# A change to a kernel

A Trainium2 kernel in raw Bass. Each change is traced through the code before it is run; then its result is given, and at the end why.

## The inputs

From the reference program:

~~~python
D_MODEL = 1024
BATCH = 1
SEQ = 256
DEPTH = 2
CHUNK = 64
HEAD_DIM = 64
A_HEADS = 8
A_WIDTH = A_HEADS * HEAD_DIM
A_LEFT_CHUNKS = 8
A_BAND = (A_LEFT_CHUNKS + 1) * CHUNK
REL_CLIP = 256
POOL_WINDOWS = (2, 4, 8, 16)
POOL_GROUPS = 4
POOL_GROUP_DIM = 128
B_WIDTH = POOL_GROUPS * POOL_GROUP_DIM
C_HEADS = 4
C_QK_WIDTH = C_HEADS * 2 * HEAD_DIM
C_V_DIM = 2 * HEAD_DIM
C_WIDTH = C_HEADS * C_V_DIM
Q_BLOCK = 128
ROPE_THETA = 500000.0
ROPE_DIM = HEAD_DIM // 4
N_BRANCH = 3
IN_SIZES = [A_WIDTH] * 3 + [B_WIDTH] + [C_QK_WIDTH] * 2 + [C_WIDTH] + [D_MODEL] * N_BRANCH
D_IN = sum(IN_SIZES)
N_EXPERTS = 64
TOP_K = 8
N_GROUPS = 8
TOPK_GROUPS = 4
EXPERT_DIM = 256
ROUTED_SCALE = 2.5
DISPATCH_BLOCK = 128
DN_ALPHA = (2 * DEPTH) ** 0.25
DN_BETA = (8 * DEPTH) ** -0.25
LN_EPS = 1e-5
RMS_EPS = 1e-5
kernel_name = "hybrid_chunk_causal_moe_trunk"
_drawn_inputs = setup_inputs
def setup_inputs(seed: int = 0) -> dict:
    key = jax.random.key(seed)
    ks = jax.random.split(key, 24)
    L, D, E, F = DEPTH, D_MODEL, N_EXPERTS, EXPERT_DIM
    def nrm(k, shape, scale):
        return jax.random.normal(k, shape, jnp.float32) * scale
    return {
        "x": nrm(ks[0], (BATCH, SEQ, D), 1.0),
        "w_in": nrm(ks[1], (L, D, D_IN), D ** -0.5),
        "rel_bias": nrm(ks[2], (L, A_HEADS, 2 * REL_CLIP + 1), 0.2),
        "pool_w": nrm(ks[3], (L, POOL_GROUPS, POOL_GROUP_DIM, POOL_GROUP_DIM), POOL_GROUP_DIM ** -0.5),
        "pool_scale": 1.0 + nrm(ks[4], (L, B_WIDTH), 0.05),
        "lambda_q1": nrm(ks[5], (L, HEAD_DIM), 0.1),
        "lambda_k1": nrm(ks[6], (L, HEAD_DIM), 0.1),
        "lambda_q2": nrm(ks[7], (L, HEAD_DIM), 0.1),
        "lambda_k2": nrm(ks[8], (L, HEAD_DIM), 0.1),
        "subln_g": 1.0 + nrm(ks[9], (L, C_V_DIM), 0.05),
        "w_branch_a": nrm(ks[10], (L, A_WIDTH, D), A_WIDTH ** -0.5),
        "w_branch_b": nrm(ks[11], (L, B_WIDTH, D), B_WIDTH ** -0.5),
        "w_branch_c": nrm(ks[12], (L, C_WIDTH, D), C_WIDTH ** -0.5),
        "w_out": nrm(ks[13], (L, D, D), D ** -0.5 * DN_BETA),
        "ln1_g": 1.0 + nrm(ks[14], (L, D), 0.05),
        "ln1_b": nrm(ks[15], (L, D), 0.02),
        "router_w": nrm(ks[16], (L, D, E), D ** -0.5),
        "router_bias": nrm(ks[17], (L, E), 0.01),
        "expert_w_gate_up": nrm(ks[18], (L, E, D, 2 * F), D ** -0.5),
        "expert_w_down": nrm(ks[19], (L, E, F, D), F ** -0.5 * DN_BETA),
        "shared_w_gate_up": nrm(ks[20], (L, D, 2 * F), D ** -0.5),
        "shared_w_down": nrm(ks[21], (L, F, D), F ** -0.5 * DN_BETA),
        "ln2_g": 1.0 + nrm(ks[22], (L, D), 0.05),
        "ln2_b": nrm(ks[23], (L, D), 0.02),
    }
def setup_inputs(seed=0):
    import zlib
    import numpy as np
    out = dict(_drawn_inputs(seed))
    spreads = {}
    factors = {}
    for name, (base, spread) in spreads.items():
        noise = np.random.default_rng([zlib.crc32(name.encode()), seed]).standard_normal(out[name].shape)
        drawn = base * np.exp(spread * noise) if base else spread * noise
        out[name] = __import__('jax').numpy.asarray(drawn.astype(out[name].dtype))
    for name, factor in factors.items():
        out[name] = (out[name] * factor).astype(out[name].dtype)
    return out
~~~

## The kernel

This version passes the check below. Parts that the changes do not touch are left out, as marked.

~~~python
from contextlib import ExitStack
import concourse.bass as bass
from concourse import mybir
F32 = mybir.dt.float32
F32R = mybir.dt.float32r
BF16 = mybir.dt.bfloat16
I32 = mybir.dt.int32
ALU = mybir.AluOpType
ACT = mybir.ActivationFunctionType
AX = mybir.AxisListType.X
P = 128
D = 1024
KD = D // P
S = 256
TT = S // P
L = 2
CHUNK = 64
WIDTH = 512
KW = WIDTH // P
NE = 64
PAIRS = NE // 2
FE = 256
KF = FE // P
SLOTS = 64
ROUNDS = S // SLOTS
# ... lines 26 to 28 left out
ALPHA = (2 * L) ** 0.25
# ... lines 30 to 33 left out
POOL_WINDOWS = (2, 4, 8, 16)
ROPE_THETA = 500000.0
# ... lines 36 to 49 stand in the diff
def unit(i):
    return i // 4, (i % 4) // 2, i % 2
def plan():
# ... lines 53 to 64 stand in the diff
    for u in range(2 * len(Z_BLOCKS)):
        tasks.append(("z", u, 0))
# ... lines 67 to 72 left out
INDEX = {task: n for n, task in enumerate(PLAN)}
RING = 4
LAST_OF_BLOCK = {}
for _n, (_kind, _b) in enumerate(BLOCKS):
    if _kind == "branch":
# ... lines 78 to 82 left out
def build(nc, x, w_in, rel_bias, pool_w, pool_scale, lambda_q1, lambda_k1, lambda_q2, lambda_k2, subln_g,
# ... lines 84 to 86 left out
    with ExitStack() as ctx:
        def sb(name, shape, dt=F32):
            return ctx.enter_context(nc.sbuf_tensor(name, shape, dt))
        def sem(name):
            return ctx.enter_context(nc.semaphore(name))
        ring_w = sb("ring_w", [P, 2, 4096])
        x_tok = sb("x_tok", [P, TT, D])
        cst = sb("cst", [P, CONST_COLS])
        ln_gb = sb("ln_gb", [P, 2, D])
        pool_w_sb = sb("pool_w_sb", [P, L, KW, P])
        pool_s_sb = sb("pool_s_sb", [P, L, KW])
        subln_sb = sb("subln_sb", [P, L])
        router_sb = sb("router_sb", [P, L, KD, NE])
        rbias_sb = sb("rbias_sb", [P, L, NE])
        before_b = sb("before_b", [P, P], BF16)
        ones_b = sb("ones_b", [P, P], BF16)
        eps = sb("eps", [P, 2])
# ... lines 104 to 108 left out
        stats = sb("stats", [P, 2, 6])
        mean_var = sb("mean_var", [P, TT, 2])
        std = sb("std", [P, TT])
        rstd = sb("rstd", [P, TT])
# ... lines 113 to 124 left out
        KB = 1024
# ... lines 126 to 131 left out
        x_hi = place("x_hi", 0, [P, KD, S], F32R)
        x_lo = place("x_lo", 8 * KB, [P, KD, S], F32R)
        x_t = place("x_t", 0, [P, KD, S])
# ... lines 135 to 144 left out
        def view(at, *shape, dt=F32):
# ... lines 146 to 148 left out
            words = size if dt == F32 else size // 2
# ... lines 150 to 178 left out
        sig = view(0, KD, S)
        merged = view(3072, KD, S)
        squares, rms = view(7168, KW, S), view(8192, KW, S)
        lam_in = view(12288, L, 4, CHUNK)
# ... lines 183 to 186 left out
        bank_gather, bank_h, bank_y, bank_t = banks[4:8]
        def const(name):
# ... lines 189 to 195 stand in the diff
        block_in = [sem("block_in0"), sem("block_in1")]
        gu_in = [sem("gu_in0"), sem("gu_in1")]
# ... lines 198 to 201 left out
        setup_done = sem("setup_done")
        setup_pool = sem("setup_pool")
        x_hi_ready = sem("x_hi_ready")
# ... lines 205 to 219 left out
        h_ready = sem("h_ready")
        var_ready = sem("var_ready")
        std_ready = sem("std_ready")
        ln_done = sem("ln_done")
# ... lines 224 to 227 left out
        shared_down = sem("shared_down")
# ... lines 229 to 239 left out
        y_done = sem("y_done")
        y_ready = sem("y_ready")
        acc_done = sem("acc_done")
# ... lines 243 to 254 left out
        def free(ins, l, task):
            ins.then_inc(bank_free[at(l, task)[1]], 1)
        def rounds_of(eng, l):
# ... lines 258 to 277 stand in the diff
                bl = l if before >= 0 else l - 1
                before %= NB
                if bl >= 0:
                    if BLOCKS[before][0] == "z":
                        sp.wait_ge(w_lo_ready, ZU * bl + 2 * BLOCKS[before][1] + 2)
# ... lines 283 to 295 stand in the diff
                elif kind == "out":
                    dst = ring_w[:, slot, :].rearrange("p (k n) -> p k n", k=KD)
                    src = w_out[l, :, 512 * b:512 * b + 512].rearrange("(k p) n -> p k n", p=P)
                elif kind == "shared_up":
                    dst = ring_w[:, slot, :]
                    src = shared_w_gate_up[l].rearrange("(p k) n -> p (k n)", k=KD)
                else:
                    dst = ring_w[:, slot, 0:KF * D].rearrange("p (k n) -> p k n", k=KF)
                    src = shared_w_down[l].rearrange("(k p) n -> p k n", p=P)
                sp.dma_start(dst, src).then_inc(block_in[slot], 16)
            def load_pair(l, slot, pair):
                sp.dma_start(gu[slot], expert_w_gate_up[l, bass.ds(2 * pair, 2)]
                             .rearrange("e (p k) n -> p e k n", k=KD)).then_inc(gu_in[slot], 16)
            def load_down(l, slot, pair):
                sp.dma_start(dn[slot], expert_w_down[l, bass.ds(2 * pair, 2)]
                             .rearrange("e (p k) n -> p e k n", k=KF)).then_inc(dn_in[slot], 16)
            start = 0
            for l in range(L):
# ... lines 314 to 316 left out
                    load_block(l, n)
# ... lines 318 to 324 stand in the diff
                load_down(l, 1, 1)
                rounds = rounds_of(sp, l)
                with sp.Fori(0, rounds * HALVES - 1) as i:
                    done = 2 * (i + start)
                    pair = 2 * ((i + 1) & (HALVES - 1))
                    for slot in range(2):
                        sp.wait_ge(up_done, done + slot + 1)
                        sp.sem_inc(loads_cleared, 1)
                        load_pair(l, slot, pair + slot)
                        sp.wait_ge(y_done, 2 * (done + slot) + 2)
                        sp.sem_inc(loads_cleared, 1)
                        load_down(l, slot, pair + slot)
                start = start + rounds * HALVES
            for t in range(TT):
                sp.wait_ge(ln_done, TT * (2 * L - 1) + t + 1)
                sp.dma_start(out[0, P * t:P * t + P, :], x_tok[:, t, :]).then_inc(out_done, 16)
            sp.wait_ge(out_done, 16 * TT)
        @block.gpsimd
        def _(pool):
            pool.memset(slot_of[:, :, ROUNDS * NE:], -1.0).then_inc(setup_pool, 1)
            pool.memset(gate_of[:, :, ROUNDS * NE:], 0.0).then_inc(setup_pool, 1)
            def split_low(l, u):
                pool.wait_ge(w_hi_ready, ZU * l + u + 1)
                pool.tensor_tensor(w_lo[u % WBUFS][:], z_chunk(u), w_hi[u % WBUFS][:].bitcast(F32),
                                   ALU.subtract).then_inc(w_lo_ready, 1)
            for l in range(L):
# ... lines 351 to 354 left out
                for task in PLAN:
# ... lines 356 to 361 left out
                    branch, qt, _ = unit(i)
                    W = P * (qt + 1)
# ... lines 364 to 366 left out
                    ins = pool.tensor_tensor(p, p, scale, ALU.mult)
                    if branch == 0:
                        ins.then_inc(probs_ready, 1)
                    else:
                        ins.then_inc(scaled, 1)
                        pool.wait_ge(scaled, l * 4 + i - 3)
                        pool.tensor_tensor(p[:, 0::2, :], p[:, 0::2, :], p[:, 1::2, :], ALU.add).then_inc(probs_ready, 1)
                for t in range(TT):
                    for n in range(2):
                        k = 3 * TT * l + 3 * t + n
                        pool.wait_ge(part_ready, k + 1)
                        src = x_tok[:, t, :].rearrange("p (q k) -> p k q", k=KD) if n == 0 else rest[t]
                        if n:
                            pool.wait_ge(rest_ready, 2 * TT * l + 2 * t + n)
                        pool.tensor_tensor(rest[t], src, parts[n][:, t], ALU.subtract).then_inc(rest_ready, 1)
# ... lines 382 to 386 left out
        def _(act):
            def load_ln(l, which):
                g, b = ((ln1_g, ln1_b), (ln2_g, ln2_b))[which]
                act.dma_start(ln_gb[:, 0, :], g[l].partition_broadcast(P)).then_inc(ln_in, 16)
                act.dma_start(ln_gb[:, 1, :], b[l].partition_broadcast(P)).then_inc(ln_in, 16)
            def load_bias(l):
                head = 2 * REL_CLIP + 1
# ... lines 394 to 434 stand in the diff
                        two = b[:].rearrange("p (c n) -> p c n", c=2)
                        if name in ("ga", "gb", "gc"):
                            v = (i - 14) % 4
                            if name != "ga":
                                wait_evac(act, l, ("branch", 0 if name == "gb" else 1, v))
                            ins = nc.scalar.activation(sig[:, 2 * v:2 * v + 2, :], two, ACT.Sigmoid)
                        elif name in ("va", "vc"):
                            ins = nc.scalar.copy((va if name == "va" else vc)[:, :, S * half:S * half + S], two)
                        else:
                            dst = {"qa": qa_t, "ka": ka_t, "qc": qc_t, "kc": kc_t, "ub": ub_t}[name]
                            ins = nc.scalar.copy(dst[:, 2 * half:2 * half + 2, :], two)
                        free(ins, l, task)
                        if i + WBUFS < ZU:
# ... lines 448 to 456 left out
                    elif kind == "turn":
                        wait_task(act, l, task)
                        branch, qt, _ = unit(i)
                        s0 = 2 * j if branch == 0 else 0
                        free(nc.scalar.copy(probs_t[:, s0:s0 + 2, 0:qt + 1, :],
                                            b[:, 0:2 * (qt + 1) * P].rearrange("p (m k n) -> p m k n", m=2, k=qt + 1)),
                             l, task)
                    elif kind == "rms":
                        wait_task(act, l, task)
                        free(nc.scalar.activation(rms[:, 2 * i:2 * i + 2, :], b[:].rearrange("p (c n) -> p c n", c=2),
                                                  ACT.Sqrt, bias=eps[:, 1:2], scale=1.0 / P), l, task)
                    elif kind == "router":
                        wait_task(act, l, task)
                        free(nc.scalar.activation(score[:], b[:, 0:TT * NE].rearrange("p (t e) -> p t e", t=TT),
                                                  ACT.Exp, scale=-1.0), l, task)
                    elif kind == "shared" and i == 0:
# ... lines 473 to 479 stand in the diff
                for t in range(TT):
                    for n in range(3):
                        src = x_tok[:, t, :].rearrange("p (q k) -> p k q", k=KD) if n == 0 else rest[t]
                        if n:
                            act.wait_ge(rest_ready, 2 * TT * l + 2 * t + n)
                        nc.scalar.copy(parts[n][:, t], src).then_inc(part_ready, 1)
                def gather_out(n, half):
                    act.wait_ge(gathered, 2 * (n + l) + half + 1)
                    nc.scalar.copy(xe_t[:, 4 * half:4 * half + 4, :],
# ... lines 489 to 492 left out
                with act.Fori(0, rounds * HALVES) as i:
                    for u in range(2):
                        n = 2 * (i + start) + u
                        act.wait_ge(up_done, n + 1)
                        nc.scalar.activation(silu_g, bank_h[:, 0:FE], ACT.Silu).then_inc(silu_ready, 1)
# ... lines 498 to 510 stand in the diff
            def step(ins):
                ins.then_inc(dve_step, 1)
                steps[0] += 1
# ... lines 514 to 520 stand in the diff
            v.memset(eps[:, 1:2], RMS_EPS).then_inc(setup_done, 1)
            def lambdas():
                dve.wait_ge(small_in, 16 * 9 * L)
                for l in range(L):
                    step(v.tensor_tensor(lam_in[:, l, 0::2, :], lam_in[:, l, 0::2, :], lam_in[:, l, 1::2, :], ALU.mult))
                    step(v.tensor_scalar(subln_sb[:, l:l + 1], subln_sb[:, l:l + 1], 1.0 - lambda_init[l], None, ALU.mult))
                settle()
                for l in range(L):
                    ins = v.tensor_reduce(lam_sum[:, l, :], lam_in[:, l, 0::2, :], AX, ALU.add)
                    if l < L - 1:
# ... lines 531 to 533 left out
                step(v.tensor_tensor(nlam[:], lam_sum[:, :, 1], lam_sum[:, :, 0], ALU.subtract))
                settle()
                for l in range(L):
                    step(v.tensor_scalar(nlam[:, l:l + 1], nlam[:, l:l + 1], -lambda_init[l], None, ALU.add))
            def norm(l, which):
# ... lines 539 to 566 stand in the diff
                dve.wait_ge(rope_ready, 4 * (l + 1))
                src, dst, other = ub_t, mixed, pooled
                for level in range(4):
                    n = 1 << level
                    g = slice(level, KW)
                    step(v.tensor_tensor(dst[:, g, n:], src[:, g, n:], src[:, g, :S - n], ALU.add))
                    step(v.tensor_copy(dst[:, g, 0:n], src[:, g, 0:n]))
                    settle()
                    src, dst, other = dst, other, dst
                for g, w in enumerate(POOL_WINDOWS):
# ... lines 577 to 580 left out
                for g, w in enumerate(POOL_WINDOWS):
                    s = (mixed, pooled)[g % 2]
                    ins = v.scalar_tensor_tensor(out=mixed[:, g, :], in0=s[:, g, :], scalar=1.0 / w, in1=ub_t[:, g, :],
# ... lines 584 to 661 left out
            def slots(n, l, col):
                iota = const("iota").unsqueeze(1).unsqueeze(1).to_broadcast([P, TT, 2, SLOTS])
                rank = slot_of[:, :, bass.ds(col, 2)].unsqueeze(3).to_broadcast([P, TT, 2, SLOTS])
                gate = gate_of[:, :, bass.ds(col, 2)].unsqueeze(3).to_broadcast([P, TT, 2, SLOTS])
# ... lines 666 to 668 left out
                v.tensor_tensor(hot, rank, iota, ALU.is_equal).then_inc(s_ready, 1)
                dve.wait_ge(s_ready, n + l + 1)
                v.tensor_tensor(gates.rearrange("p t (e c) -> p t e c", e=2), hot, gate, ALU.mult).then_inc(sg_ready, 1)
            start = 0
            for l in range(L):
                for task in PLAN:
                    kind, i, j = task
                    b = bank(l, task)
# ... lines 677 to 689 stand in the diff
                        wait_task(dve, l, task)
                        if i >= 2:
                            wait_task(dve, l, ("turn", i - 2, 1 if unit(i - 2)[0] == 0 else 0))
                        if branch == 0:
# ... lines 694 to 696 left out
                            add = bias_rev[:, m:m + 3:2, 0:W][:, :, ::-1]
                        else:
                            add = const("mask")[:, S - W:S].unsqueeze(1).to_broadcast([P, 2, W])
                        free(v.scalar_tensor_tensor(out=probs[i % 2][:, j::2, 0:W],
# ... lines 701 to 716 left out
                    elif kind == "pv":
                        branch, qt, g = unit(i)
# ... lines 719 to 721 left out
                        if i == 7:
                            for k in range(4, 8):
                                wait_evac(dve, l, ("pv", k, 0))
                            v.tensor_tensor(squares, yc_t, yc_t, ALU.mult).then_inc(squares_ready, 1)
                    elif kind == "rope":
# ... lines 727 to 732 left out
                        free(v.tensor_tensor(turned, pair, const("sin").unsqueeze(1).to_broadcast([P, 2, S]), ALU.mult),
                             l, task)
                        step(v.tensor_tensor(plain, raw, const("cos").unsqueeze(1).to_broadcast([P, 2, S]), ALU.mult))
                        settle()
                        wait_evac(dve, l, task)
                        v.tensor_tensor(raw, plain, turned, ALU.add).then_inc(rope_ready, 1)
# ... lines 739 to 745 left out
                    elif kind == "rms":
# ... lines 747 to 750 left out
                        v.scalar_tensor_tensor(out=y, in0=y, scalar=subln_sb[:, l:l + 1], in1=r, op0=ALU.mult,
                                               op1=ALU.mult).then_inc(yc_ready, 1)
                    elif kind == "branch":
# ... lines 754 to 760 left out
                        else:
                            add = pooled[:, 2 * (j % 2):2 * (j % 2) + 2, :]
                            if i == 2 and j >= 2:
                                dve.wait_ge(merged_ready, 4 * l + j - 1)
                            free(v.tensor_tensor(add, pair, s, ALU.mult), l, task)
                            wait_evac(dve, l, task)
                            if i == 1:
                                wait_evac(dve, l, ("branch", 0, j))
                            ins = v.tensor_tensor(m, m, add, ALU.add)
# ... lines 770 to 772 left out
                                ins.then_inc(merged_ready, 1)
                    elif kind == "shared" and i == 1:
# ... lines 775 to 781 stand in the diff
                    if task == ("router", 0, 0):
# ... lines 783 to 788 left out
                with dve.Fori(0, rounds * HALVES) as i:
                    for u in range(2):
                        n = 2 * (i + start) + u
                        dve.wait_ge(silu_ready, n + 1)
                        v.tensor_tensor(hid, silu_g, bank_h[:, FE:2 * FE], ALU.mult).then_inc(hid_ready, 1)
# ... lines 794 to 798 left out
                        for h in range(2):
                            dve.wait_ge(y_done, 2 * n + h + 1)
                            v.tensor_copy(y_sb[:, 512 * h:512 * h + 512], bank_y[:]).then_inc(y_ready, 1)
                start = start + rounds * HALVES
                norm(l, 1)
# ... lines 804 to 810 stand in the diff
                    pe.wait_ge(bank_free[b], uses)
            def block_ready(l, n):
# ... lines 813 to 816 left out
            for l in range(L):
                for task in PLAN:
                    kind, i, j = task
                    if task == ("xt", 1, 0):
                        pe.wait_ge(merged_ready, 4 * (l + 1))
                        for t in range(TT):
                            for h in range(2):
                                n = BLOCK_OF["out", h]
                                if t == 0:
                                    block_ready(l, n)
# ... lines 827 to 833 stand in the diff
                        wait_evac(pe, l, ("shared", 1, 0))
# ... lines 835 to 840 left out
                        ins.then_inc(shared_down, 1)
# ... lines 842 to 858 stand in the diff
                                wait_evac(pe, l, ("xt", 0, g))
                        pe.wait_ge(w_lo_ready, ZU * l + i + 1)
                        hi, lo = w_hi[i % WBUFS], w_lo[i % WBUFS]
                        by_token = Z_BLOCKS[i // 2][0] in ("va", "vc")
                        for c in range(2):
                            cols = slice(P * c, P * c + P)
                            for k in range(KD):
                                for a, w in ((0, 0), (0, 1), (1, 0)):
                                    wk, xk = (hi, lo)[a][:, k, :], (x_hi, x_lo)[w][:, k, :]
                                    if by_token:
                                        lhs, rhs = (x_hi, x_lo)[a][:, k, cols], (hi, lo)[w][:, k, :]
# ... lines 870 to 873 left out
                    elif kind == "scores":
                        branch, qt, g = unit(i)
                        W = P * (qt + 1)
# ... lines 877 to 885 left out
                    elif kind == "turn":
                        branch, qt, g = unit(i)
# ... lines 888 to 893 left out
                    elif kind == "pv":
                        branch, qt, g = unit(i)
                        for k in range(2 if branch == 0 else 1):
                            wait_evac(pe, l, ("turn", i, k))
                        if i in (0, 4):
                            first = 4 if branch == 0 else 10
                            wait_evac(pe, l, ("z", first, 0))
                            wait_evac(pe, l, ("z", first + 1, 0))
                        for m in range(4 if branch == 0 else 2):
                            for kt in range(qt + 1):
                                if branch == 0:
# ... lines 905 to 908 left out
                                    val = vc[:, kt, P * (2 * g + m):P * (2 * g + m) + P]
# ... lines 910 to 915 stand in the diff
                    elif kind == "pool":
                        pe.wait_ge(mixed_ready, l + 1)
                        if l == 0:
                            pe.wait_ge(small_in, 16 * 9 * L)
                        for c in range(2):
                            g = 2 * i + c
                            ins = mm(b[:, S * c:S * c + S], pool_w_sb[:, l, g, :], mixed[:, g, :], start=True, stop=True)
                    elif kind == "rms":
# ... lines 924 to 926 left out
                    elif kind == "branch":
                        n = BLOCK_OF["branch", i]
                        if j == 0:
                            block_ready(l, n)
                            if i == 0:
                                for k in range(4):
                                    wait_evac(pe, l, ("pv", k, 0))
# ... lines 934 to 944 left out
                    elif kind == "router":
                        for g in range(4):
                            wait_evac(pe, l, ("xt", 1, g))
                        for t in range(TT):
                            for k in range(KD):
                                ins = mm(b[:, NE * t:NE * t + NE], x_t[:, k, P * t:P * t + P], router_sb[:, l, k, :],
                                         start=(k == 0), stop=(k == KD - 1))
                    elif kind == "shared":
                        n = BLOCK_OF["shared_up", 0]
                        if i == 0:
                            block_ready(l, n)
                        for c in range(2):
                            col = FE * i + P * c
                            for k in range(KD):
                                ins = mm(b[:, S * c:S * c + S], slot_of_block(n, KD)[:, k, col:col + P], x_t[:, k, :],
# ... lines 960 to 965 stand in the diff
                        mm(b[:, 2 * NE:3 * NE], ones_b[:], sel_b[:, 0, :], start=True, stop=False)
                        ins = mm(b[:, 2 * NE:3 * NE], ones_b[:], sel_b[:, 1, :], start=False, stop=True)
                    ins.then_inc(bank_ready, 1)
                def gather(n, half):
                    for c in range(4):
                        k = 4 * half + c
                        for t in range(TT):
                            for part in range(3):
# ... lines 974 to 984 stand in the diff
                pe.wait_ge(part_ready, 3 * TT * (l + 1))
# ... lines 986 to 989 left out
                with pe.Fori(0, rounds * HALVES) as i:
                    for u in range(2):
                        n = 2 * (i + start) + u
                        pe.wait_ge(gu_in[u], 16 * (i + start) + 16)
                        for k in range(KD):
# ... lines 995 to 1015 left out
                        for h in range(2):
                            if h:
                                pe.wait_ge(y_ready, 2 * (n + l) + 3)
                            for k in range(KF):
                                for e in range(2):
                                    ins = mm(bank_y[SLOTS * e:SLOTS * e + SLOTS, :],
                                             hid_t[:, k, SLOTS * e:SLOTS * e + SLOTS],
                                             dn[u][:, e, k, 512 * h:512 * h + 512], start=(k == 0), stop=(k == KF - 1))
                            ins.then_inc(y_done, 1)
# ... lines 1025 to 1027 left out
                                pe.wait_ge(xe_ready, 2 * (n + 1 + l) + 1)
                            gather(n + 1, h)
# ... lines 1030 to 1038 stand in the diff
    c = np.zeros((P, CONST_COLS), np.float32)
    def put(name, value):
# ... lines 1041 to 1043 left out
    half = ROPE_DIM // 2
    inv = np.float32(ROPE_THETA) ** (-np.arange(0, ROPE_DIM, 2, dtype=np.float32) / np.float32(ROPE_DIM))
    ang = np.arange(S, dtype=np.float32)[:, None] * inv[None, :].astype(np.float32)
    cos, sin = np.ones((P, S), np.float32), np.zeros((P, S), np.float32)
    rotate = np.zeros((P, P), np.float32)
    for base in (0, CHUNK):
        for n in range(half):
# ... lines 1051 to 1058 left out
    mask = np.zeros((P, S), np.float32)
# ... lines 1060 to 1091 left out
~~~

## The check

Each version is built for the chip and then run in the instruction-level simulator with its race detector on. The run must end, and the outputs must be finite and agree with the reference within bounds. A version can fail by a data race, a semaphore race, a deadlock, NaN or inf, wrong values, a read of memory that it has not written, or a refusal by the build. The simulator fills memory that was never written with NaN and refuses most reads of bytes that still belong to an earlier tile.

## Change 1, to the kernel above

~~~diff
--- before.py
+++ after.py
@@ -36,14 +36,14 @@
 ROPE_DIM = 16
 CONST = {}
 CONST_COLS = 0
-for _name, _width in (("cos", S), ("sin", S), ("ident", P), ("rotate", P), ("mask", S), ("iota", SLOTS),
+for _name, _width in (("ident", P), ("cos", S), ("sin", S), ("rotate", P), ("mask", S), ("iota", SLOTS),
                       ("earlier", GROUPS * GROUPS), ("before", P), ("ones", P), ("ramp", 4 * 16)):
     CONST[_name] = (CONST_COLS, CONST_COLS + _width)
     CONST_COLS += _width
 Z_BLOCKS = [("qa", 0), ("ka", 512), ("va", 1024), ("qc", 2048), ("kc", 2560), ("vc", 3072), ("ub", 1536),
             ("ga", 3584), ("ga", 4096), ("gb", 4608), ("gb", 5120), ("gc", 5632), ("gc", 6144)]
-BLOCKS = ([("z", b) for b in range(9)] + [("branch", 0)] + [("z", 9), ("z", 10), ("branch", 1)]
-          + [("z", 11), ("z", 12), ("branch", 2), ("out", 0), ("out", 1), ("shared_up", 0), ("shared_down", 0)])
+BLOCKS = ([("z", b) for b in range(10)] + [("branch", 0), ("z", 10), ("z", 11), ("branch", 1), ("z", 12),
+          ("branch", 2), ("out", 0), ("out", 1), ("shared_up", 0), ("shared_down", 0)])
 NB = len(BLOCKS)
 WBUFS = 3
 UNITS = 8
@@ -53,12 +53,12 @@
     sc = lambda i: [("scores", i, 0), ("scores", i, 1)]
     tr = lambda i: [("turn", i, j) for j in range(2 if unit(i)[0] == 0 else 1)]
     after = {
-        6: sc(0), 7: tr(0) + sc(1), 8: [("pv", 0, 0)] + tr(1) + sc(2) + [("rope", 0, 0), ("rope", 0, 1)],
-        9: [("pv", 1, 0)] + tr(2) + sc(3), 10: [("pv", 2, 0)] + tr(3) + [("rope", 1, 0), ("rope", 1, 1)],
-        11: [("pv", 3, 0)], 12: sc(4), 13: tr(4) + sc(5), 14: [("pv", 4, 0)] + tr(5) + sc(6),
-        15: [("pv", 5, 0)] + tr(6) + sc(7) + [("pool", 0, 0), ("pool", 1, 0)],
-        16: [("pv", 6, 0)] + tr(7), 17: [("pv", 7, 0)] + [("branch", 0, j) for j in range(4)],
-        18: [("rms", 0, 0), ("rms", 1, 0)],
+        4: sc(0), 5: sc(1), 6: tr(0) + sc(2), 7: [("pv", 0, 0)] + tr(1) + sc(3),
+        8: [("pv", 1, 0)] + tr(2) + [("rope", 0, 0), ("rope", 0, 1)], 9: [("pv", 2, 0)] + tr(3),
+        10: [("pv", 3, 0), ("rope", 1, 0), ("rope", 1, 1)], 11: sc(4), 12: sc(5), 13: tr(4) + sc(6),
+        14: [("pv", 4, 0)] + tr(5) + sc(7), 15: [("pv", 5, 0)] + tr(6), 16: [("pv", 6, 0)] + tr(7),
+        17: [("pv", 7, 0)] + [("branch", 0, j) for j in range(4)], 18: [("pool", 0, 0), ("pool", 1, 0)],
+        19: [("rms", 0, 0), ("rms", 1, 0)],
         21: [("branch", 1, j) for j in range(4)], 25: [("branch", 2, j) for j in range(4)],
     }
     tasks = [("xt", 0, g) for g in range(4)]
@@ -189,7 +189,9 @@
             a, b = CONST[name]
             return cst[:, a:b]
         ident = const("ident")
-        x_in = sem("x_in")
+        x_in = [sem(f"x_in{t}") for t in range(TT)]
+        const_in = sem("const_in")
+        first_in = sem("first_in")
         small_in = sem("small_in")
         bias_in = sem("bias_in")
         ln_in = sem("ln_in")
@@ -258,20 +260,22 @@
             eng.wait_ge(count_ready, l + 1)
             most = eng.value_load(count_i[0:1, l:l + 1], min_val=1, max_val=S)
             return eng.snap((most + (SLOTS - 1)) >> 6).with_bounds(min_val=1, max_val=ROUNDS)
+        def x_tile(t, j):
+            return t[:, 4 * (j % 2):4 * (j % 2) + 4, P * (j // 2):P * (j // 2) + P]
         def z_chunk(u):
             return ring_w[:, BLOCK_OF_Z[u // 2] % 2, :].rearrange("p (k n) -> p k n", k=KD)[
                 :, :, S * (u % 2):S * (u % 2) + S]
         HALVES = PAIRS // 2
-        def norm_std(act, l, which):
-            for t in range(TT):
-                act.wait_ge(var_ready, TT * (2 * l + which) + t + 1)
-                nc.scalar.activation(std[:, t:t + 1], mean_var[:, t, 1:2], ACT.Sqrt,
-                                     bias=eps[:, 0:1]).then_inc(std_ready, 1)
+        def norm_std(act, l, which, t):
+            act.wait_ge(var_ready, TT * (2 * l + which) + t + 1)
+            nc.scalar.activation(std[:, t:t + 1], mean_var[:, t, 1:2], ACT.Sqrt,
+                                 bias=eps[:, 0:1]).then_inc(std_ready, 1)
         block = ctx.enter_context(nc.Block())
         @block.sync
         def _(sp):
-            sp.dma_start(x_tok[:], x.rearrange("a (t p) d -> p (a t) d", p=P)).then_inc(x_in, 16)
-            sp.dma_start(cst[:], consts).then_inc(x_in, 16)
+            sp.dma_start(cst[:, 0:P], consts[:, 0:P]).then_inc(x_in[0], 16)
+            for t in range(TT):
+                sp.dma_start(x_tok[:, t, :], x[0, P * t:P * t + P, :]).then_inc(x_in[t], 16)
             def load_block(l, n):
                 kind, b = BLOCKS[n]
                 slot, before = n % 2, n - 2
@@ -283,13 +287,17 @@
                     elif before in LAST_OF_BLOCK:
                         wait_task(sp, bl, LAST_OF_BLOCK[before])
                     elif BLOCKS[before][0] == "out":
-                        sp.wait_ge(h_ready, TT * bl + TT)
+                        sp.wait_ge(h_ready, 2 * TT * (bl + 1))
                     else:
                         sp.wait_ge(shared_down, bl + 1)
                 if kind == "z":
                     c = Z_BLOCKS[b][1]
                     dst = ring_w[:, slot, :].rearrange("p (k n) -> p k n", k=KD)
                     src = w_in[l, :, c:c + WIDTH].rearrange("(p k) n -> p k n", k=KD)
+                    if (l, n) == (0, 0):
+                        sp.dma_start(dst[:, :, 0:S], src[:, :, 0:S]).then_inc(first_in, 16)
+                        sp.dma_start(cst[:, P:], consts[:, P:]).then_inc(const_in, 16)
+                        dst, src = dst[:, :, S:], src[:, :, S:]
                 elif kind == "branch":
                     dst = ring_w[:, slot, :].rearrange("p (k n) -> p k n", k=KW)
                     src = (w_branch_a, w_branch_b, w_branch_c)[b][l].rearrange("(k p) n -> p k n", p=P)
@@ -318,7 +326,7 @@
                 wait_task(sp, l, ("z", ZU - 1, 0))
                 load_pair(l, 0, 0)
                 load_down(l, 0, 0)
-                sp.wait_ge(h_ready, TT * l + TT)
+                sp.wait_ge(h_ready, 2 * TT * (l + 1))
                 for n in range(NB - 2, NB):
                     load_block(l, n)
                 load_pair(l, 1, 1)
@@ -394,41 +402,47 @@
                 rows = bass.AP(tensor=rel_bias.tensor, offset=rel_bias.offset + l * 8 * head + REL_CLIP - P + 1,
                                ap=[[1, P], [head, 8], [1, S]])
                 act.dma_start(bias_rev, rows).then_inc(bias_in, 16)
-            smalls = 0
-            for l in range(L):
-                for n, vec in enumerate((lambda_q1, lambda_k1, lambda_q2, lambda_k2)):
-                    act.dma_start(lam_in[:, l, n, :], vec[l].partition_broadcast(P)).then_inc(small_in, 16)
-                act.dma_start(rbias_sb[:, l, :], router_bias[l].partition_broadcast(P)).then_inc(small_in, 16)
-                act.dma_start(router_sb[:, l], router_w[l].rearrange("(p k) e -> p k e", k=KD)).then_inc(small_in, 16)
-                act.dma_start(pool_w_sb[:, l], pool_w[l].rearrange("g c d -> c g d")).then_inc(small_in, 16)
-                with nc.allow_non_contiguous_dma(reason="a few hundred words, once"):
-                    act.dma_start(pool_s_sb[:, l], pool_scale[l].rearrange("(g p) -> p g", p=P)).then_inc(small_in, 16)
-                    act.dma_start(subln_sb[:, l:l + 1], subln_g[l].rearrange("(p a) -> p a", a=1)).then_inc(small_in, 16)
-            load_bias(0)
-            load_ln(0, 0)
+            def load_smalls():
+                for l in range(L):
+                    for n, vec in enumerate((lambda_q1, lambda_k1, lambda_q2, lambda_k2)):
+                        act.dma_start(lam_in[:, l, n, :], vec[l].partition_broadcast(P)).then_inc(small_in, 16)
+                    act.dma_start(rbias_sb[:, l, :], router_bias[l].partition_broadcast(P)).then_inc(small_in, 16)
+                    act.dma_start(router_sb[:, l], router_w[l].rearrange("(p k) e -> p k e", k=KD)).then_inc(small_in, 16)
+                    act.dma_start(pool_w_sb[:, l], pool_w[l].rearrange("g c d -> c g d")).then_inc(small_in, 16)
+                    with nc.allow_non_contiguous_dma(reason="a few hundred words, once"):
+                        act.dma_start(pool_s_sb[:, l], pool_scale[l].rearrange("(g p) -> p g", p=P)).then_inc(small_in, 16)
+                        act.dma_start(subln_sb[:, l:l + 1], subln_g[l].rearrange("(p a) -> p a", a=1)).then_inc(small_in, 16)
             def split_high(l, u):
                 n = BLOCK_OF_Z[u // 2]
-                if u % 2 == 0:
+                if (l, u) == (0, 0):
+                    act.wait_ge(first_in, 16)
+                elif u % 2 == 0 or (l, u) == (0, 1):
                     act.wait_ge(block_in[n % 2], 16 * (l * (NB // 2) + n // 2 + 1))
                 nc.scalar.copy(w_hi[u % WBUFS][:], z_chunk(u)).then_inc(w_hi_ready, 1)
             start = 0
             for l in range(L):
-                for u in range(WBUFS):
-                    split_high(l, u)
                 for task in PLAN:
                     kind, i, j = task
                     b = bank(l, task)
-                    if l == 0 and task == ("z", 4, 0):
+                    if l == 0 and task == ("z", 2, 0):
                         act.wait_ge(lam_ready, 1)
                         nc.scalar.activation(lam_sum[:], lam_sum[:], ACT.Exp).then_inc(lam_exp, 1)
                     if kind == "xt" and i == 0:
                         wait_task(act, l, task)
-                        nc.scalar.copy(x_hi[:, 2 * j:2 * j + 2, :],
-                                       b[:].rearrange("p (c n) -> p c n", c=2)).then_inc(x_hi_ready, 1)
+                        nc.scalar.copy(x_tile(x_hi, j), b[:].rearrange("p (c n) -> p c n", c=4)).then_inc(x_hi_ready, 1)
+                        if j == 3:
+                            if l == 0:
+                                for u in range(WBUFS):
+                                    split_high(0, u)
+                                    if u == 0:
+                                        load_smalls()
+                                        load_bias(0)
+                            else:
+                                act.wait_ge(ln_done, TT * 2 * l)
+                            load_ln(l, 0)
                     elif kind == "xt" and j % 2 == 0:
                         wait_task(act, l, task)
-                        free(nc.scalar.copy(x_t[:, 2 * j:2 * j + 2, :], b[:].rearrange("p (c n) -> p c n", c=2)),
-                             l, task)
+                        free(nc.scalar.copy(x_tile(x_t, j), b[:].rearrange("p (c n) -> p c n", c=4)), l, task)
                     elif kind == "z":
                         wait_task(act, l, task)
                         name, half = Z_BLOCKS[i // 2][0], i % 2
@@ -473,7 +487,8 @@
                         wait_task(act, l, task)
                         free(nc.scalar.activation(sh_silu, b[:].rearrange("p (c n) -> p c n", c=2), ACT.Silu), l, task)
                     if task == ("branch", 2, 3):
-                        norm_std(act, l, 0)
+                        for t in range(TT):
+                            norm_std(act, l, 0, t)
                     if task == ("xt", 1, 2):
                         act.wait_ge(ln_done, TT * 2 * l + TT)
                         load_ln(l, 1)
@@ -498,13 +513,17 @@
                         gather_out(n + 1, 0)
                         gather_out(n + 1, 1)
                 start = start + rounds * HALVES
-                norm_std(act, l, 1)
+                if l + 1 < L:
+                    act.wait_ge(y_done, 4 * start)
+                    split_high(l + 1, 0)
+                for t in range(TT):
+                    norm_std(act, l, 1, t)
+                    if l + 1 < L:
+                        split_high(l + 1, t + 1)
                 if l + 1 < L:
                     act.wait_ge(xe_ready, 2 * (2 * start + l) + 2)
                     act.sem_inc(loads_cleared, 1)
-                    act.wait_ge(ln_done, TT * (2 * l + 1) + TT)
                     load_bias(l + 1)
-                    load_ln(l + 1, 0)
         @block.vector
         def _(dve):
             steps = [0]
@@ -514,7 +533,7 @@
             def settle():
                 dve.wait_ge(dve_step, steps[0])
             v = nc.vector
-            dve.wait_ge(x_in, 32)
+            dve.wait_ge(const_in, 16)
             v.tensor_copy(before_b[:], const("before")).then_inc(setup_done, 1)
             v.tensor_copy(ones_b[:], const("ones")).then_inc(setup_done, 1)
             v.memset(eps[:, 0:1], LN_EPS).then_inc(setup_done, 1)
@@ -539,28 +558,27 @@
                 k = 2 * l + which
                 dve.wait_ge(ln_in, 32 * (k + 1))
                 for t in range(TT):
-                    if which == 0:
-                        dve.wait_ge(h_ready, TT * l + t + 1)
-                    else:
-                        dve.wait_ge(acc_done, l + 1)
                     row = x_tok[:, t, :]
                     for h in range(2):
+                        if which == 0:
+                            dve.wait_ge(h_ready, 2 * TT * l + 2 * t + h + 1)
+                        else:
+                            dve.wait_ge(acc_done, 2 * TT * l + TT * h + t + 1)
                         part = x_tok[:, t, 512 * h:512 * h + 512]
                         step(v.scalar_tensor_tensor(out=part, in0=part, scalar=ALPHA, in1=acc[t][h][:],
                                                     op0=ALU.mult, op1=ALU.add))
-                    settle()
-                    for h in range(2):
-                        step(v.bn_stats(stats[:, h, :], x_tok[:, t, 512 * h:512 * h + 512]))
+                        settle()
+                        step(v.bn_stats(stats[:, h, :], part))
                     settle()
                     v.bn_aggr(mean_var[:, t, :], stats[:].rearrange("p a b -> p (a b)")).then_inc(var_ready, 1)
+                    dve.wait_ge(var_ready, TT * k + t + 1)
+                    step(v.scalar_tensor_tensor(out=row, in0=row, scalar=mean_var[:, t, 0:1], in1=ln_gb[:, 0, :],
+                                                op0=ALU.subtract, op1=ALU.mult))
                     dve.wait_ge(std_ready, TT * k + t + 1)
                     step(v.reciprocal(rstd[:, t:t + 1], std[:, t:t + 1]))
                     settle()
-                    step(v.tensor_scalar(row, row, mean_var[:, t, 0:1], rstd[:, t:t + 1], ALU.subtract, ALU.mult))
-                    settle()
-                    step(v.tensor_tensor(row, row, ln_gb[:, 0, :], ALU.mult))
-                    settle()
-                    v.tensor_tensor(row, row, ln_gb[:, 1, :], ALU.add).then_inc(ln_done, 1)
+                    v.scalar_tensor_tensor(out=row, in0=row, scalar=rstd[:, t:t + 1], in1=ln_gb[:, 1, :],
+                                           op0=ALU.mult, op1=ALU.add).then_inc(ln_done, 1)
             def pool_windows(l):
                 wait_evac(dve, l, ("z", 12, 0))
                 wait_evac(dve, l, ("z", 13, 0))
@@ -677,13 +695,13 @@
                     pair = b[:].rearrange("p (c n) -> p c n", c=2)
                     if kind == "xt" and i == 0:
                         dve.wait_ge(x_hi_ready, 4 * l + j + 1)
-                        free(v.tensor_tensor(x_lo[:, 2 * j:2 * j + 2, :], pair,
-                                             x_hi[:, 2 * j:2 * j + 2, :].bitcast(F32), ALU.subtract), l, task)
+                        free(v.tensor_tensor(x_tile(x_lo, j), b[:].rearrange("p (c n) -> p c n", c=4),
+                                             x_tile(x_hi, j).bitcast(F32), ALU.subtract), l, task)
                         if (l, j) == (0, 3):
                             lambdas()
                     elif kind == "xt" and j % 2 == 1:
                         wait_task(dve, l, task)
-                        free(v.tensor_copy(x_t[:, 2 * j:2 * j + 2, :], pair), l, task)
+                        free(v.tensor_copy(x_tile(x_t, j), b[:].rearrange("p (c n) -> p c n", c=4)), l, task)
                     elif kind == "scores":
                         branch, qt, g = unit(i)
                         W = P * (qt + 1)
@@ -775,7 +793,7 @@
                         wait_task(dve, l, task)
                         wait_evac(dve, l, ("shared", 0, 0))
                         free(v.tensor_tensor(sh_t, sh_silu, pair, ALU.mult), l, task)
-                    if task == ("z", 13, 0):
+                    if task == ("pv", 5, 0):
                         pool_windows(l)
                     if task == ("branch", 2, 3):
                         norm(l, 0)
@@ -804,7 +822,6 @@
         @block.tensor
         def _(pe):
             mm = nc.tensor.matmul
-            pe.wait_ge(setup_done, 4)
             def acquire(l, task):
                 n, b, uses = at(l, task)
                 if uses:
@@ -827,7 +844,7 @@
                                 for k in range(KD):
                                     ins = mm(acc[t][h][:], merged[:, k, P * t:P * t + P], slot_of_block(n, KD)[:, k, :],
                                              start=(k == 0), stop=(k == KD - 1))
-                            ins.then_inc(h_ready, 1)
+                                ins.then_inc(h_ready, 1)
                     if kind == "rank":
                         n = BLOCK_OF["shared_down", 0]
                         block_ready(l, n)
@@ -842,17 +859,13 @@
                     acquire(l, task)
                     b = bank(l, task)
                     if kind == "xt":
-                        if i == 0 and j == 0:
-                            if l == 0:
-                                pe.wait_ge(x_in, 32)
-                            else:
-                                pe.wait_ge(ln_done, TT * 2 * l)
-                        if i == 1 and j == 0:
-                            pe.wait_ge(ln_done, TT * (2 * l + 1))
-                        for c in range(2):
-                            for t in range(TT):
-                                ins = nc.tensor.transpose(b[:, S * c + P * t:S * c + P * t + P],
-                                                          x_tok[:, t, 2 * j + c::KD], ident)
+                        t = j // 2
+                        if i == 0 and l == 0:
+                            pe.wait_ge(x_in[t], 32 if t == 0 else 16)
+                        else:
+                            pe.wait_ge(ln_done, TT * (2 * l - 1 + i) + t + 1)
+                        for c in range(4):
+                            ins = nc.tensor.transpose(b[:, P * c:P * c + P], x_tok[:, t, 4 * (j % 2) + c::KD], ident)
                     elif kind == "z":
                         if i == 0:
                             for g in range(4):
@@ -910,6 +923,8 @@
                                 ins = mm(o, val, probs_t[:, m, kt, :], start=(kt == 0), stop=(kt == qt))
                     elif kind == "rope":
                         wait_evac(pe, l, ("z", (6, 8)[i] + j, 0))
+                        if l == 0:
+                            pe.wait_ge(const_in, 16)
                         for c in range(2):
                             ins = mm(b[:, S * c:S * c + S], const("rotate"), (qc_t, kc_t)[i][:, 2 * j + c, :],
                                      start=True, stop=True)
@@ -960,6 +975,8 @@
                                          start=(k == 0), stop=(k == KD - 1))
                     elif kind == "rank":
                         pe.wait_ge(sel_ready, l + 1)
+                        if l == 0:
+                            pe.wait_ge(setup_done, 4)
                         mm(b[:, 0:NE], before_b[:], sel_b[:, 0, :], start=True, stop=True)
                         mm(b[:, NE:2 * NE], ones_b[:], sel_b[:, 0, :], start=True, stop=False)
                         mm(b[:, NE:2 * NE], before_b[:], sel_b[:, 1, :], start=False, stop=True)
@@ -974,11 +991,12 @@
                                 ins = mm(bank_gather[:, P * c:P * c + P], parts[part][:, t, k, :], onehot[:, t, :],
                                          start=(t == 0 and part == 0), stop=(t == TT - 1 and part == 2))
                     ins.then_inc(gathered, 1)
-                def combine(half):
+                def combine(half, last=False):
                     for t in range(TT):
                         ins = mm(acc[t][half][:], gates_t[:, P * t:P * t + P], y_sb[:, 512 * half:512 * half + 512],
                                  start=False, stop=True, skip_group_check=True)
-                    return ins
+                        if last:
+                            ins.then_inc(acc_done, 1)
                 rounds = rounds_of(pe, l)
                 for task in PLAN[-RING:]:
                     wait_evac(pe, l, task)
@@ -1030,9 +1048,9 @@
                 start = start + rounds * HALVES
                 pe.wait_ge(gates_t_ready, 2 * start + l + 1)
                 pe.wait_ge(y_ready, 2 * (2 * start + l) + 1)
-                combine(0)
+                combine(0, last=True)
                 pe.wait_ge(y_ready, 2 * (2 * start + l) + 2)
-                combine(1).then_inc(acc_done, 1)
+                combine(1, last=True)
                 pe.wait_ge(xe_ready, 2 * (2 * start + l) + 2)
 def _constants():
     import numpy as np
~~~

### Trace

1. The diff, hunk by hunk.
 - `CONST` order moves `ident` first. `BLOCKS` and `after` are reordered.
 - `x_in` becomes two semaphores; `const_in` and `first_in` are new.
 - `x_tile` is new; `norm_std` takes `t`.
 - Sync: `cst`, `x_tok` and block (0,0) are loaded in pieces. The `h_ready` targets become `2 * TT * (l + 1)`.
 - Scalar: the small loads and `load_ln(l, 0)` move behind `("xt", 0, 3)`. `split_high` for the next layer moves into the layer's tail, behind `y_done`.
 - Vector: head wait on `const_in`; `norm` works per half with two fused operations; `x_tile` indexing; `pool_windows` moves to `("pv", 5, 0)`.
 - Tensor: the head wait `setup_done` moves to `rank`; `h_ready` and `acc_done` are incremented more finely; transposes go by token tile.

2. Split loads. `x_in[0]` gets 16 from `cst[:, 0:P]` and 16 from `x_tok[:, 0, :]`; the wait is 32, the full sum. `x_in[1]` gets 16 and is waited at 16. The Trainium skill's DMA page says only the full count means the data landed, and both waits are full. `ident` is columns 0 to 127, so transposes need only the first piece. Does anyone read later columns too early? Vector waits `const_in` 16 first. The rotate matmul waits `const_in` when `l == 0`. `_constants` fills through `put(name, ...)`, so the order follows `CONST`.

3. Block (0,0). Columns 0:256 increment `first_in`, columns 256:512 increment `block_in[0]` once. Unit 0 waits `first_in`; unit 1 waits `block_in[0]` at 16 by the added `(l, u) == (0, 1)`; unit 2 waits `block_in[1]` at 16. GpSimd reads the same chunk after `w_hi_ready`, hence after the load. NB: 10 + 5 + 5 = 20, even as before, so per-slot counts `l * (NB // 2)` hold.

4. Ring order. n=10 is branch 0, 11 z10, 12 z11, 13 branch 1, 14 z12, 15 branch 2. Can Scalar's lookahead of three deadlock? After z19 it splits unit 22, block 12, whose load waits for branch 0; those tasks stand after z17, earlier in every stream. After z21 it splits unit 24, block 14, which follows block 13 (waits z10's low splits, units 20 and 21) and waits for units 22 and 23, split after z19 and z20. Branch 1 is not needed. No cycle.

5. Plan order. sc(2) follows tr(0) and sc(3) follows tr(1), matching `("turn", i - 2, ...)`; sc(6) follows tr(4), sc(7) follows tr(5). `probs_t` is single: each turn(i) stands after pv(i-1) on TensorE, and matmuls complete in program order, so Scalar's overwrite follows the read. pv0 after z7 has va (units 4, 5); pv4 after z14 has vc (10, 11). rope 0 after z8 and rope 1 after z10 have units 6 to 9; sc(4) comes after z11. All producers precede.

6. Pool. `pool_windows` runs after pv5 on Vector and waits z12, z13 and `rope_ready` of `4 * (l + 1)`, all earlier. The pool matmuls now stand after pv7 and branch 0. Do `squares` (words 7168 to 8191) or `merged` (3072 to 5119) cover `mixed`, which is now read later? The views of `mixed` and `pooled` are in left-out lines; the printed lines show no overlap. This stays an open risk.

7. Start. `load_smalls` comes after unit 0's split. Vector's `lambdas()` sits after freeing xt 3 and waits `small_in` 288; Scalar issues these loads without needing `lambdas`. Then Vector needs `lam_exp`, which Scalar gives at `("z", 2, 0)`; units 0 and 1 need only `x_lo`, already written, and GpSimd's low splits. It runs through.

8. Removed `setup_done` wait. `before_b` and `ones_b` are read in `rank`, where the wait now stands. `eps` is read by Scalar at rms and in `norm_std`, behind `squares_ready` or `var_ready`, signalled by Vector instructions long after the memset; in between `settle()` and other waits separate them, and the skill's pages call the Vector queue strict FIFO. Closed.

9. Transposes. j=0..3 give t=0,0,1,1 and k = 0..3, 4..7, 0..3, 4..7. `x_tile` yields [128, 4, 128] at the same k and t, against a bank seen as `c=4`, 512 words. Wait values for i=1, l=0: 1 for t=0, 2 for t=1. For i=0, l=1: 3 and 4, the second norm of layer 0. `x_t` lies over `x_hi`, whose z readers are finished before the out matmuls.

10. `norm`. `h_ready` rises in order (t,h) = 1, 2, 3, 4, as waited by `2 * t + h + 1`. `acc_done` rises (h,t): 1, 2, 3, 4; the wait `TT * h + t + 1` for (t=0,h=1) is 3. Reading `acc[0][0]` beside a write to another `acc` raises the bank question: each takes 512 fp32, one full bank. `mean_var` is read after `var_ready`, `rstd` after `settle()`; that settle covers the centred `row` as well. `stats` is rewritten only after `bn_aggr` was waited for. Algebra: (x - mean) * g * rstd + b, unchanged.

11. `ln_gb`. `load_ln(l, 0)` for l=1 waits `ln_done` 4, every earlier reader. `ln_in` order is unchanged. `load_bias(l + 1)` keeps its `xe_ready` wait; both `var_ready` counts precede it.

12. Early split. Scalar waits `y_done` of `4 * start`: each of 2 * start passes increments twice, so all expert matmuls are complete. Sync holds `load_pair(l, 0, 0)` until the last z unit, which suggests `w_hi`/`w_lo` share room with `gu[0]`/`dn[0]`; their last readers are covered. Still unfinished may be `combine`, reading `gates_t` and `y_sb`; their places are left out. Units 1 and 2 follow `var_ready`. In `load_block` the blocks loaded wait only for shared-expert tasks, and Sync's expert loop ahead of them waits for passes that are complete by then, so `norm_std` is not held for ever.

13. PSUM at the layer turn: transposes reuse ring banks after `ln_done`, with `y_ready`, `gates_t_ready` and `xe_ready` already waited. Closed.

14. Weighing: all counts, orders and shapes traced agree. The riskiest new access is Scalar's `w_hi[0]` write in the layer's tail, closed for the expert weights by `act.wait_ge(y_done, 4 * start)`. Overlaps in left-out placements, for it or for `mixed`, could still give a data race. The forecast is a pass.

Verdict before the run: it passes the check (chance of passing: 69 in 100).

### Result

The version passed the check.

## Why change 1 passed

A near version failed with a semaphore race:

~~~text
SemaphoreRace: PE (I-2142) waits for semaphore $100 x_in >= 32, which can be met by SP (I-72) (incremented it to 16), SP (I-73) (incremented it to 32) and also by SP (I-73) (incremented it to 32), SP (I-74) (incremented it to 48): on hardware the wait may pass after either.
~~~

From that version to this one:

~~~diff
--- before.py
+++ after.py
@@ -190,5 +190,5 @@
             return cst[:, a:b]
         ident = const("ident")
-        x_in = sem("x_in")
+        x_in = [sem(f"x_in{t}") for t in range(TT)]
         const_in = sem("const_in")
         first_in = sem("first_in")
@@ -274,7 +274,7 @@
         @block.sync
         def _(sp):
-            sp.dma_start(cst[:, 0:P], consts[:, 0:P]).then_inc(x_in, 16)
+            sp.dma_start(cst[:, 0:P], consts[:, 0:P]).then_inc(x_in[0], 16)
             for t in range(TT):
-                sp.dma_start(x_tok[:, t, :], x[0, P * t:P * t + P, :]).then_inc(x_in, 16)
+                sp.dma_start(x_tok[:, t, :], x[0, P * t:P * t + P, :]).then_inc(x_in[t], 16)
             def load_block(l, n):
                 kind, b = BLOCKS[n]
@@ -862,5 +862,5 @@
                         t = j // 2
                         if i == 0 and l == 0:
-                            pe.wait_ge(x_in, 16 * (t + 2))
+                            pe.wait_ge(x_in[t], 32 if t == 0 else 16)
                         else:
                             pe.wait_ge(ln_done, TT * (2 * l - 1 + i) + t + 1)
~~~

The place most easily broken is the split of the first loads. Three DMAs leave the sync queue: `cst[:, 0:P]`, `x_tok[:, 0, :]` and `x_tok[:, 1, :]`. The first transposes need the first two only.

In the near version all three add 16 to one `x_in`, and PE waits for `16 * (t + 2)`, which is 32 at t = 0. The message says that 32 can be met by I-72 and I-73, or by I-73 and I-74. In the order of the code these are likely the `cst` piece, tile 0 and tile 1. Nothing orders their completions, so the wait could pass with `ident` or tile 0 not landed.

Here `x_in = [sem(f"x_in{t}") for t in range(TT)]` separates them. `x_in[0]` receives 16 + 16, and `pe.wait_ge(x_in[t], 32 if t == 0 else 16)` waits for that whole sum; `x_in[1]` receives 16 and is waited at 16. Each wait therefore needs every increment its semaphore ever gets.

The rule comes from the message and from the Trainium skill's DMA page, which warns of DMAs in flight that share a semaphore. The other pieces follow it: `first_in` and `const_in` each get one increment of 16. The old kernel shared `x_in` safely, since its two DMAs summed to 32 and every wait was for 32.

The trace in hindsight. The forecast was right. Step 2 decided it: it added up the increments on `x_in[0]` and found 32 "the full sum". Step 3 did the same for `first_in`. Step 2 left unsaid the danger the near version shows, that a partial sum could be met by the later tile's DMA.

Step 6 rested on left-out views for `mixed`, and step 12 guessed at what `w_hi` shares room with and left `gates_t` and `y_sb` open. The pass shows that the race detector found no such overlap in this run; it settles nothing about the chip.

To carry over. When one load is split into several DMAs with waits between them, list every increment each semaphore can have in flight at a wait, and check that the wait value cannot be reached without the DMAs whose data is read.
